# A change to a kernel

A Trainium2 kernel in raw Bass. Each change is traced through the code before it is run; then its result is given, and at the end why.

## The inputs

From the reference program:

~~~python
D_MODEL = 1024
BATCH = 1
SEQ = 128
DEPTH = 1
DEC_BATCH = 1
DEC_SEQ = 1024
PAST_LEN = 128
GRID_W = 64
CONV_WIDTH = D_MODEL // 2
MLSTM_HEADS = 4
MLSTM_DH = (D_MODEL // 2) // MLSTM_HEADS
MLSTM_W = MLSTM_HEADS * MLSTM_DH
MLSTM_CHUNK = 64
N_DIRS = 2
IN_COLS = 3 * CONV_WIDTH + 4 * MLSTM_W + 2 * N_DIRS * MLSTM_HEADS
PEER_HEADS = 8
PEER_DQ = 256
PEER_NKEYS = 128
PEER_N = PEER_NKEYS * PEER_NKEYS
PEER_TOPK = 16
PEER_BLOCK = 128
EPS = 1e-6
kernel_name = 'hymba_shortconv_bimlstm_peer_dit_step'
_drawn_inputs = setup_inputs
def setup_inputs(seed: int = 0) -> dict:
    key = jax.random.key(seed)
    ks = jax.random.split(key, 24)
    nrm = jax.random.normal
    D = D_MODEL
    f = jnp.float32
    return {
        'x_prompt': nrm(ks[0], (BATCH, SEQ, D), f),
        'x_sample': nrm(ks[1], (DEC_BATCH, DEC_SEQ, D), f),
        'state_C': 0.5 * nrm(ks[2], (DEC_BATCH, DEPTH, N_DIRS, MLSTM_HEADS, MLSTM_DH, MLSTM_DH), f),
        'state_n': 0.5 * nrm(ks[3], (DEC_BATCH, DEPTH, N_DIRS, MLSTM_HEADS, MLSTM_DH), f),
        'state_m': nrm(ks[4], (DEC_BATCH, DEPTH, N_DIRS, MLSTM_HEADS), f),
        'c': nrm(ks[5], (DEC_BATCH, D), f),
        'c_ctx': nrm(ks[6], (D,), f),
        'w_ada': 0.5 * D ** -0.5 * nrm(ks[7], (DEPTH, D, 6 * D), f),
        'b_ada': 0.01 * nrm(ks[8], (DEPTH, 6 * D), f),
        'g_norm1': 1.0 + 0.01 * nrm(ks[9], (DEPTH, D), f),
        'w_in': D ** -0.5 * nrm(ks[10], (DEPTH, D, IN_COLS), f),
        'b_igate': 0.1 * nrm(ks[11], (DEPTH, N_DIRS, MLSTM_HEADS), f),
        'b_fgate': 3.0 + 0.1 * nrm(ks[12], (DEPTH, N_DIRS, MLSTM_HEADS), f),
        'conv_w': 3.0 ** -0.5 * nrm(ks[13], (DEPTH, 3, CONV_WIDTH), f),
        'conv_b': 0.01 * nrm(ks[14], (DEPTH, CONV_WIDTH), f),
        'g_mlstm': 1.0 + 0.01 * nrm(ks[15], (DEPTH, MLSTM_HEADS, MLSTM_DH), f),
        'w_out': D ** -0.5 * nrm(ks[16], (DEPTH, D, D), f),
        'g_norm2': 1.0 + 0.01 * nrm(ks[17], (DEPTH, D), f),
        'peer_wq': D ** -0.5 * nrm(ks[18], (DEPTH, D, PEER_HEADS * PEER_DQ), f),
        'peer_k1': (PEER_DQ // 2) ** -0.5 * nrm(ks[19], (DEPTH, PEER_NKEYS, PEER_DQ // 2), f),
        'peer_k2': (PEER_DQ // 2) ** -0.5 * nrm(ks[20], (DEPTH, PEER_NKEYS, PEER_DQ // 2), f),
        'peer_u': D ** -0.5 * nrm(ks[21], (DEPTH, PEER_N, D), f),
        'peer_v': 0.3 * nrm(ks[22], (DEPTH, PEER_N, D), f),
        'g_final': 1.0 + 0.01 * nrm(ks[23], (D,), f),
    }
def setup_inputs(seed=0):
    import zlib
    import numpy as np
    out = dict(_drawn_inputs(seed))
    spreads = {}
    factors = {'state_C': 33.956,
     'state_n': 51.495,
     'state_m': 22.08,
     'g_norm1': 2.841,
     'conv_b': 44.738,
     'g_mlstm': 64.0,
     'g_norm2': 60.64,
     'g_final': 32.042}
    for name, (base, spread) in spreads.items():
        noise = np.random.default_rng([zlib.crc32(name.encode()), seed]).standard_normal(out[name].shape)
        drawn = base * np.exp(spread * noise) if base else spread * noise
        out[name] = __import__('jax').numpy.asarray(drawn.astype(out[name].dtype))
    for name, factor in factors.items():
        out[name] = (out[name] * factor).astype(out[name].dtype)
    return out
~~~

## The kernel

This version passes the check below. Parts that the changes do not touch are left out, as marked.

~~~python
from contextlib import ExitStack
import concourse.bass as bass
from concourse import mybir
ALU = mybir.AluOpType
ACT = mybir.ActivationFunctionType
F32 = mybir.dt.float32
U32 = mybir.dt.uint32
X = mybir.AxisListType.X
P = 128
D = 1024
KC = D // P
NT = 9
TOK = NT * P
BANK = 512
HEADS = 4
DH = 128
GRID = 64
PH = 8
TOPK = 16
KEYS = 128
EPS = 1e-6
LOW = -1.0e30
# ... lines 23 to 29 stand in the diff
def carry_wait(nc, t, engine):
    spot = t["carry"]
# ... lines 32 to 34 left out
        return nc.gpsimd.tensor_tensor(spot[:, 1:2], t["ident"][:, 0:1], t["ident"][:, 0:1], ALU.add)
    else:
        nc.vector.memset(spot[:, 2:3], 0.0)
def modulation_stage(nc, ctx, t, ident, hT, room, gates, g_in, started):
# ... lines 39 to 43 left out
    with ExitStack() as own:
        def sb(name, shape):
            return own.enter_context(nc.sbuf_tensor(name, shape, F32))
        def psum(name, shape):
            return own.enter_context(nc.psum_tensor(name, shape, F32))
        def sem(name):
            return ctx.enter_context(nc.semaphore(name))
# ... lines 51 to 54 left out
        g1, gain, shift = sb("g1", [P, KC]), sb("gain", [P, KC, 2]), sb("shift", [P, KC, 2])
# ... lines 56 to 58 left out
        cond_in, bias_in, g1_in = sem("cond_in"), sem("bias_in"), sem("g1_in")
# ... lines 60 to 65 stand in the diff
        mod_out = sem("mod_out")
# ... lines 67 to 93 left out
                for tensor, name in zip(gates, ("w_gate", "b_gate", "m0")):
# ... lines 95 to 224 left out
def mod_vector(t, cond, v):
    return t["mod"][cond, v * D:(v + 1) * D].partition_broadcast(P)
def context_stage(nc, ctx, t, ident, hT, gates, s, room, cx, og0, cg0):
    W = DH + 1
    HD = HEADS * DH
    NL = NT - 1
    ORDER = (3, 2, 1, 0)
    wg, gb, m0 = gates
    w, qT, kT, vT = s["w"], s["qT"], s["kT"], s["vT"]
    times, cols, masks, select = s["times"], s["cols"], s["masks"], s["select"]
    conv, gm = s["conv"], s["gm"]
    h2 = s["ch2"]
    with ExitStack() as own:
        def sb(name, shape, dt=F32):
            return own.enter_context(nc.sbuf_tensor(name, shape, dt))
        def psum(name, shape):
            return own.enter_context(nc.psum_tensor(name, shape, F32))
        def sem(name):
            return ctx.enter_context(nc.semaphore(name))
# ... lines 244 to 250 left out
        x1, gate1, gain, shift = (slab[:, (KC + j) * D:(KC + j + 1) * D] for j in range(4))
# ... lines 252 to 261 left out
        new, tmp = sb("new", [P, 2, HEADS, W]), sb("ctx_tmp", [P, HEADS, P])
# ... lines 263 to 271 left out
        best, pos = sb("ctx_best", [P, TOPK]), sb("ctx_pos", [P, TOPK], U32)
        where, picked = sb("ctx_where", [P, 2, TOPK], U32), sb("ctx_picked", [P, 2, TOPK])
# ... lines 274 to 280 stand in the diff
            return four[:, b].rearrange("p (h n) -> p h n", h=HEADS)
        def wide(b):
            return four[:, b:b + 2, 0:2 * W].rearrange("p b (h n) -> p b h n", h=2)
        def pairs(a):
# ... lines 285 to 290 stand in the diff
        sides_done, sides_taken = sem("c_sides_done"), sem("c_sides_taken")
        spread, argued, exped = sem("c_spread"), sem("c_argued"), sem("c_exped")
        weighted, ready = sem("c_weighted"), sem("c_ready")
        kv_done, kv_taken, num_done, num_taken = sem("c_kv_done"), sem("c_kv_taken"), sem("c_num_done"), sem("c_num_taken")
        h_meansq, h_rooted, h_ready, h_turned = sem("c_h_meansq"), sem("c_h_rooted"), sem("c_h_ready"), sem("c_h_turned")
        cat_ready, mixed, mix_read = sem("c_cat_ready"), sem("c_mixed"), sem("c_mix_read")
# ... lines 297 to 300 left out
        s_done, s_copied, sc_read = sem("c_s_done"), sem("c_s_copied"), sem("c_sc_read")
# ... lines 302 to 307 stand in the diff
                for n, h in enumerate(ORDER):
                    for kind in range(KINDS):
                        if n:
                            sp.wait_ge(kind_used, (n - 1) * KINDS + kind + 1)
                        sp.dma_start(w[:, kind], t["w_in"][h, kind]).then_inc(w_in[kind], 16)
                    if n == 0:
                        sp.dma_start(conv[:], t["conv"]).then_inc(small_in, 16)
# ... lines 315 to 326 left out
                for d in range(2):
                    sp.wait_ge(kv_taken, d + 1)
                    sp.dma_start(t["new_C"][d].rearrange("h k v -> k h v"), new[:, d, :, 0:DH]).then_inc(state_out, 16)
                    for h in range(HEADS):
                        sp.dma_start(t["new_n"][d, h], new[:, d, h, DH:W]).then_inc(state_out, 16)
                sp.wait_ge(mixed, 1)
                for h in range(PH):
                    if h >= 4:
                        sp.wait_ge(q_done, h - 3)
                    sp.dma_start(wq[:, h % 4], t["wq"][:, :, h * 2 * P:(h + 1) * 2 * P]).then_inc(wq_in[h % 4], 16)
# ... lines 337 to 343 stand in the diff
                nc.gpsimd.memset(vtok[:, :, DH:W], 1.0)
# ... lines 345 to 361 left out
                for k in range(cx["early"]):
# ... lines 363 to 365 left out
                    ).then_inc(cx["rows_in"][k], 16)
# ... lines 367 to 377 stand in the diff
                    for kind in range(KINDS):
                        pe.wait_ge(w_in[kind], 16 * n + 16)
                        for k in range(KC):
# ... lines 381 to 386 stand in the diff
                    for b, kind in ((0, K), (1, V)):
# ... lines 388 to 393 left out
                def project_half(n, kind, half):
                    if n >= 2:
                        pe.wait_ge(first_taken, n - 1)
                    a, b = half * BANK, (half + 1) * BANK
                    for k in range(KC):
                        last = nc.tensor.matmul(pp[n % 2][:, a:b], w[:, kind, k, :], hT[:, k, P + a:P + b],
                                                start=(k == 0), stop=(k == KC - 1))
                    last.then_inc(first_done, 1)
                def project_first(n, kind):
                    for half in range(2):
                        project_half(n, kind, half)
# ... lines 405 to 412 left out
                def numerators(d):
                    pe.wait_ge(ready, d + 1)
                    pe.wait_ge(num_taken, d + 1)
                    for h in range(HEADS):
                        last = nc.tensor.matmul(wide(0)[:, h // 2, h % 2], seen[:, d, h], vtok[:, h], start=True,
# ... lines 418 to 424 stand in the diff
                        for c in range(NT):
                            at = ((d * 2 + kind) * NT + c) * HEADS
# ... lines 427 to 430 left out
                for d in range(2):
# ... lines 432 to 435 left out
                    last.then_inc(spread, 1)
                pe.wait_ge(sides_taken, 3)
                pe.wait_ge(cols_ready, 1)
                outer(0)
# ... lines 440 to 446 stand in the diff
                    last = nc.tensor.transpose(heads(2)[:, h], hsum[:, h], ident[:])
# ... lines 448 to 450 left out
                pe.wait_ge(wo_in, 32)
                for a in range(2):
                    for k in range(KC):
# ... lines 454 to 460 stand in the diff
                                               h2[:, k * P:(k + 1) * P], ident[:])
# ... lines 462 to 484 left out
                for h in range(PH):
                    if h + 1 < PH:
# ... lines 487 to 497 stand in the diff
                    act.wait_ge(g_args, d + 1)
                    for at, a, b in DECAY_PARTS:
                        row = times[at:at + HEADS, d, 0:b - a]
# ... lines 501 to 514 left out
                nc.scalar.copy(t["carry"][:, 0:1], ident[:, 0:1]).then_inc(g_log, 1)
# ... lines 516 to 521 left out
# ... lines 522 to 529 stand in the diff
                nc.scalar.activation(flat_cols[:, :, 0], by_kind[:, :, 0], ACT.Copy, scale=-1.0)
                nc.scalar.copy(flat_cols[:, :, 1], by_kind[:, :, 1]).then_inc(cols_ready, 1)
# ... lines 532 to 557 left out
                def soften(h):
                    act.wait_ge(chosen, h + 1)
                    nc.scalar.activation(ex[:, h], best[:], ACT.Exp, bias=neg_best[:],
                                         accum_out=z[:, h:h + 1]).then_inc(softened, 1)
                take_query(0)
                for h in range(PH):
                    if h + 1 < PH:
# ... lines 565 to 586 stand in the diff
                dve.drain()
# ... lines 588 to 597 stand in the diff
# ... lines 598 to 786 left out
BODY = ["ktok", "og", "vtok", "s", "u0", "a0", "cg", "kv0", "xg", "num0", "k", "a1", "u1", "bg", "kv1", "q",
# ... lines 788 to 795 left out
    at = (h, BODY.index(name))
    return [(g, x) for g, x in JOBS if (g, BODY.index(x)) <= at]
def job_done(h, name):
    return len(jobs_until(h, name))
# ... lines 800 to 805 left out
def mixer_stage(nc, ctx, t, ident, hT, s, cx, wo, gfin, wo_in):
    W = DH + 1
    NL = NT - 1
# ... lines 809 to 812 left out
    with ExitStack() as own:
        def sb(name, shape):
            return own.enter_context(nc.sbuf_tensor(name, shape, F32))
        def sem(name):
# ... lines 817 to 828 stand in the diff
# ... lines 829 to 831 left out
        mixed = sb("mixed_rows", [P, 2, NL * P])
        dot, gelu, wt, rz = sb("c_dot", [P, PH * TOPK]), sb("c_gelu", [P, PH * TOPK]), cx["wt"], sb("c_rz", [P, PH])
        acc = cx["acc"]
# ... lines 835 to 841 stand in the diff
        V_PICKS = sum(map(sum, BESIDE)) - PICKS
        cx["v_done"] = V_PICKS
        cx["begun"] = min(PICKS + V_PICKS + RS, 2 * PICKS)
        c_rows_in, c_read, c_gelued = cx["rows_in"], cx["read"], sem("c_gelued")
        jobs_done, free = sem("jobs_done"), [sem("region_free0"), sem("region_free1")]
        masked, den_ready, squared = sem("masked"), sem("den_ready"), sem("h_squared")
# ... lines 848 to 858 stand in the diff
            return reg(name)[:, 0:NL * P]
# ... lines 860 to 866 left out
        with nc.Block() as block:
            @block.sync
            def _(sp):
                def load_w(h, name):
                    sp.dma_start(w[:, PROJ[name]], t["w_in"][h, PROJ[name]]).then_inc(w_in[PROJ[name]], 16)
# ... lines 872 to 881 stand in the diff
                        if name in PROJ and to < HEADS and not (name in HANDED_ON and h == HEADS - 1):
                            sp.wait_ge(jobs_done, job_done(h, name))
                            load_w(to, name)
                        if name == "bg" and h == HEADS - 1:
                            sp.wait_ge(jobs_done, job_done(h, "bg"))
# ... lines 887 to 898 stand in the diff
                            sp.wait_ge(jobs_done, job_done(h, "num0"))
                            sp.dma_start(states[:, NL - 1], t["state"][1, h]).then_inc(state_in[1], 16)
# ... lines 901 to 908 stand in the diff
                    nc.gpsimd.memset(t["junk"][:, r:r + 1], 1.0).then_inc(free[r], 1)
                nc.gpsimd.memset(vtok[:, :, DH:W], 1.0)
                pool.drain()
                for d in range(2):
                    nc.gpsimd.memset(t["junk"][:, 2 + d:3 + d], 1.0).then_inc(mixed_out[d], 16)
# ... lines 914 to 930 left out
            def _(pe):
# ... lines 932 to 939 left out
                def mix_first(a, ks):
                    for k in ks:
                        nc.tensor.matmul(mix0[:, a * BANK:(a + 1) * BANK], cat0[:, k, :],
                                         wo[:, k, a * BANK:(a + 1) * BANK], start=(k == 0),
                                         stop=(k == 2 * HEADS - 1))
                def body(h):
# ... lines 946 to 968 left out
                    def spread(parts, name, d):
                        take(f"{name}{d}")
                        for at, a, b in parts:
                            first = max(a, P)
                            last = nc.tensor.matmul(reg(f"{name}{d}")[:, first - P:b - P], select[at:at + HEADS, h],
                                                    times[at:at + HEADS, d, first - a:b - a], start=True, stop=True)
                        last.then_inc(jobs_done, 1)
# ... lines 976 to 1008 left out
# ... lines 1009 to 1016 stand in the diff
                        last = nc.tensor.transpose(tiles("hT")[:, c], hsum[:, c, :], ident[:])
                    last.then_inc(jobs_done, 1)
                    if h < HEADS - 1:
# ... lines 1020 to 1027 stand in the diff
                pe.wait_ge(mixed_out[0], 16)
# ... lines 1029 to 1031 left out
            def _(act):
                EVICT = {"q": (qT, float(DH) ** -0.5), "k": (kT, 1.0), "v": (vT, 1.0)}
                def body(h):
# ... lines 1035 to 1048 left out
                    def exps(d):
# ... lines 1050 to 1058 left out
                        for c in range(NL):
                            last = nc.scalar.activation(kw[:, c, :], ktok[:, c, :], ACT.Copy,
# ... lines 1061 to 1066 stand in the diff
                            last = nc.scalar.activation(out[:, c, :], wide_at(f"num{d}", c)[:, 0:DH], ACT.Copy,
                                                        scale=den[:, 1, c:c + 1])
                        last.then_inc(free[region_of(f"num{d}")], 1)
                    def squares():
                        act.wait_ge(combined, h + 1)
# ... lines 1072 to 1083 left out
                    act.wait_ge(ready, 2 * h + 2)
# ... lines 1085 to 1088 left out
                    nc.scalar.activation(den[:, 1, :], den[:, 0, :], ACT.Sqrt).then_inc(rooted, 1)
                    evict_next("v")
# ... lines 1091 to 1108 stand in the diff
                            nc.vector.tensor_tensor(by_head, by_head,
                                                    rz[:].unsqueeze(2).to_broadcast([P, PH, TOPK]), ALU.mult)
# ... lines 1111 to 1120 stand in the diff
                            dve.drain()
# ... lines 1122 to 1124 left out
                def body(h):
# ... lines 1126 to 1202 left out
                    dve.wait_ge(jobs_done, job_done(h, "hT"))
                    last = nc.vector.scalar_tensor_tensor(out=cat0[:, HEADS + h, :], in0=toks("hT")[:, 0:P],
                                                          scalar=gm[:, h:h + 1], in1=og[:, 0:P], op0=ALU.mult,
                                                          op1=ALU.mult)
# ... lines 1207 to 1219 stand in the diff
    NL = NT - 1
    RING = 8
    DIAG = 2
    UNIT = TOPK
# ... lines 1224 to 1231 left out
    with ExitStack() as own:
        def sb(name, shape, dt=F32):
            return own.enter_context(nc.sbuf_tensor(name, shape, dt))
        def psum(name, shape):
            return own.enter_context(nc.psum_tensor(name, shape, F32))
        def sem(name):
            return ctx.enter_context(nc.semaphore(name))
        wq = sb("wq", [P, KC, PH * 2 * P])
# ... lines 1240 to 1250 stand in the diff
        sc = qs
# ... lines 1252 to 1263 left out
        dot, gelu, wt = sb("dot", [P, 2, TOPK]), sb("gelu", [P, 2, TOPK]), sb("wt", [P, 2, TOPK])
# ... lines 1265 to 1267 left out
        acc = [banks[:, 0:2 * BANK], cx["acc"]]
        ps_q, ps_s = (banks[:, b * BANK:b * BANK + 2 * P].rearrange("p (s n) -> p s n", s=2) for b in (2, 5))
# ... lines 1270 to 1276 stand in the diff
        rows_in = [sem(f"rows_in{s}") for s in range(RING)]
# ... lines 1278 to 1280 left out
        diagonal, summed = sem("diagonal"), sem("summed")
# ... lines 1282 to 1306 stand in the diff
                        sp.dma_start(gate2[:], mod_vector(t, 1, 5)).then_inc(gate2_in, 16)
                    sp.wait_ge(y_ready, i + 1)
                    sp.dma_start(t["y"][i], x1[:]).then_inc(y_out, 16)
                    if i + 1 < NL:
                        sp.wait_ge(handed, i + 1)
                        sp.dma_start(next_x[:], t["x"][i + 2]).then_inc(x_in, 16)
# ... lines 1313 to 1316 left out
            def _(pool):
# ... lines 1318 to 1325 left out
                for i in range(NL):
                    for h in range(PH):
                        pool.wait_ge(chosen, i * PH + h + 1)
                        for k in range(UNIT):
# ... lines 1330 to 1337 stand in the diff
                                out=uv[:, k % RING, :], out_offset=None, in_=t["uv"],
# ... lines 1339 to 1414 left out
                def soften(i, h):
                    act.wait_ge(chosen, i * PH + (h + 1))
                    nc.scalar.activation(ex[:, h % 2], best[:], ACT.Exp, bias=low[:],
                                         accum_out=z[:, h % 2:h % 2 + 1]).then_inc(softened, 1)
# ... lines 1419 to 1462 left out
            def _(dve):
# ... lines 1464 to 1524 left out
                def residual(n, gate1):
                    if n:
# ... lines 1527 to 1533 stand in the diff
                                                   op0=ALU.mult, op1=ALU.add, accum_out=next_st[:, 0:1])
                    dve.drain()
                    nc.vector.tensor_scalar(next_st[:, 1:2], next_st[:, 0:1], 1.0 / D, EPS, ALU.mult, ALU.add)\
                        .then_inc(next_meansq, 1)
                def modulate(n, gain, shift):
                    dve.wait_ge(next_rooted, n + 1)
                    nc.vector.reciprocal(next_st[:, 3:4], next_st[:, 2:3])
                    dve.drain()
                    nc.vector.scalar_tensor_tensor(out=next_h[:], in0=next_x[:], scalar=next_st[:, 3:4], in1=gain,
                                                   op0=ALU.mult, op1=ALU.mult)
                    dve.drain()
                    nc.vector.tensor_tensor(next_h[:], next_h[:], shift, ALU.add).then_inc(normed, 1)
# ... lines 1546 to 1576 left out
                begun = PICKS + cx["v_done"]
# ... lines 1578 to 1593 stand in the diff
# ... lines 1594 to 1624 left out
def build(nc, t):
    with ExitStack() as ctx:
        def sb(name, shape):
            return ctx.enter_context(nc.sbuf_tensor(name, shape, F32))
        ident = sb("ident", [P, P])
        t["junk"], t["tock"], t["carry"] = sb("junk", [P, 8]), sb("tock", [P, 2]), sb("carry", [P, 3])
        t["ident"] = ident
        started = t["started"] = ctx.enter_context(nc.semaphore("started"))
        place = sb("hT_then_w_out", [P, KC * TOK])
        hT = place[:].rearrange("p (k n) -> p k n", k=KC)
        wo = place[:, 0:KC * D].rearrange("p (k n) -> p k n", k=KC)
# ... lines 1636 to 1641 stand in the diff
                return early.enter_context(nc.sbuf_tensor(name, shape, dt))
# ... lines 1643 to 1656 stand in the diff
                                    ("vT", [P, NL * P]), ("times", [P, 2, P + BANK]),
                                    ("cols", [P, 2, 2, NT, HEADS]), ("masks", [P, 2, P]), ("select", [P, HEADS, P]),
# ... lines 1659 to 1665 stand in the diff
                cx["banks"] = early.enter_context(nc.psum_tensor("banks", [P, 6 * BANK], F32))[:]
                mixer_stage(nc, ctx, t, ident, hT, s, cx, wo, gfin, wo_in)
            peer_stage(nc, ctx, t, ident, room, cx, wo, gfin, wo_in)
def layouts(i):
    import numpy as np
    a = {k: np.asarray(v) for k, v in i.items()}
    w_in = a["w_in"][0]
    def spread(g):
        wide = np.zeros(g.shape[:-1] + (32,), g.dtype)
        wide[..., :HEADS] = g
        return wide.reshape(g.shape[:-2] + (P,))
    out = {
        "x": np.concatenate([a["x_prompt"].reshape(1, P, D), a["x_sample"].reshape(NT - 1, P, D)]),
        "cond": np.stack([a["c_ctx"], a["c"][0]]).reshape(2, KC, P).transpose(2, 1, 0),
        "w_ada": a["w_ada"][0].reshape(KC, P, 12, 512).transpose(2, 1, 0, 3),
# ... lines 1681 to 1687 stand in the diff
        "conv": np.concatenate([a["conv_w"][0], a["conv_b"]]).reshape(4, 4, P).transpose(2, 1, 0),
# ... lines 1689 to 1712 left out
~~~

## The check

Each version is built for the chip and then run in the instruction-level simulator with its race detector on. The run must end, and the outputs must be finite and agree with the reference within bounds. A version can fail by a data race, a semaphore race, a deadlock, NaN or inf, wrong values, a read of memory that it has not written, or a refusal by the build. The simulator fills memory that was never written with NaN and refuses most reads of bytes that still belong to an earlier tile.

## Change 1, to the kernel above

~~~diff
--- before.py
+++ after.py
@@ -23,7 +23,9 @@
 DROPPED = -3.0e38
 KINDS = 7
 CG, XG, BG, Q, K, V, OG = range(KINDS)
-SPANS = [(0, 512), (512, 1024), (1024, TOK)]
+GATES = 4 * HEADS
+THIRDS = 3
+THIRD = TOK // THIRDS
 NEG_U_PARTS = ((0, 0, P + BANK), (32, P + BANK, TOK))
 DECAY_PARTS = ((64, 0, P + BANK), (96, P + BANK, TOK))
 TIME_ROWS = (0, 32, 64, 96)
@@ -60,6 +62,7 @@
         piece_in = t["piece_in"] = [sem(f"piece_in{j}") for j in range(SLOTS)]
         x_in = t["x_in"] = [sem(f"x_in{i}") for i in range(NT)]
         mod_zeroed, ps_zeroed, silu_done = sem("mod_zeroed"), sem("ps_zeroed"), sem("silu_done")
+        t["ps_zeroed"] = ps_zeroed
         piece_used, biased, columns_done = sem("piece_used"), sem("biased"), sem("columns_done")
         gain_ready, meansq, rooted, scaled = sem("gain_ready"), sem("meansq"), sem("rooted"), sem("scaled")
         turned, low_evicted, high_evicted = sem("turned"), sem("low_evicted"), sem("high_evicted")
@@ -274,7 +277,9 @@
         iota, neg_best = sb("ctx_iota", [P, TOPK]), sb("ctx_neg_best", [P, 1])
         ex, z, expert = s["cex"], s["cz"], s["cexpert"]
         four = psum("ctx_four", [P, 4, BANK])
-        gp = four[:].rearrange("p b n -> p (b n)")[:, 0:3 * BANK]
+        gate_sums = four[:, 3, 0:THIRD]
+        raw = tmp[:].rearrange("p h n -> p (h n)")[:, 0:THIRD]
+        RAW_ROWS = 32 * (THIRDS - 1) + GATES
         ps_cols = four[:, 3]
         pp = [psum(f"ctx_pp{j}", [P, 2 * BANK]) for j in range(2)]
         def heads(b):
@@ -285,6 +290,7 @@
             return a.rearrange("p (b h) n -> p b h n", b=2)
         w_in = s["w_in"]
         kind_used, head_taken = sem("c_kind_used"), sem("c_head_taken")
+        g_raw, g_kept, sums_zeroed = sem("g_raw"), sem("g_kept"), t["ps_zeroed"]
         g_proj, g_forget, g_log, g_args = sem("g_proj"), sem("g_forget"), sem("g_log"), sem("g_args")
         g_exp, g_turned, cols_ready, gp_taken = sem("g_exp"), sem("g_turned"), sem("cols_ready"), sem("gp_taken")
         consts, small_in, wo_in, vec_in = sem("c_consts"), sem("c_small_in"), sem("c_wo_in"), sem("c_vec_in")
@@ -302,6 +308,7 @@
         chosen, softened = sem("c_chosen"), sem("c_softened")
         first_done, first_taken = sem("c_first_done"), sem("c_first_taken")
         state_out = sem("c_state_out")
+        late, late_in = t["late"], t["x_in"][0]
         with nc.Block() as block:
             @block.sync
             def _(sp):
@@ -337,7 +344,11 @@
                     if h == 3:
                         sp.wait_ge(normed, 1)
                         sp.dma_start(t["x1c"], x1).then_inc(state_out, 16)
+                for vector, v in (("gain", 4), ("gate1", 2), ("shift", 3)):
+                    sp.dma_start(late[vector][:], mod_vector(t, 1, v)).then_inc(late_in, 16)
+                sp.dma_start(late["next_x"][:], t["g_norm2"].partition_broadcast(P)).then_inc(late_in, 16)
                 sp.wait_ge(state_out, 16 * 12)
+                sp.wait_ge(late_in, 16 + 64)
             @block.gpsimd
             def _(pool):
                 nc.gpsimd.memset(select[:], 1.0)
@@ -367,11 +378,22 @@
             @block.tensor
             def _(pe):
                 pe.wait_ge(t["g_in"], 48)
-                for a, b in SPANS:
-                    for k in range(KC):
-                        last = nc.tensor.matmul(gp[:, a:b], wg[:, k, :], hT[:, k, a:b], start=(k == 0),
+                pe.wait_ge(sums_zeroed, 3 + 1)
+                for k in range(KC):
+                    for j in range(THIRDS):
+                        last = nc.tensor.matmul(gate_sums[32 * j:32 * j + GATES], wg[:, k, :],
+                                                hT[:, k, j * THIRD:(j + 1) * THIRD], start=(k == 0),
                                                 stop=(k == KC - 1))
-                last.then_inc(g_proj, 1)
+                last.then_inc(g_raw, 1)
+                def spread_gates():
+                    pe.wait_ge(g_kept, 1)
+                    for j in range(THIRDS):
+                        rows = slice(32 * j, 32 * j + GATES)
+                        for kind in range(4):
+                            first = 32 * j + HEADS * kind
+                            last = nc.tensor.matmul(four[32 * kind:32 * kind + HEADS, j, 0:THIRD],
+                                                    ident[rows, first:first + HEADS], raw[rows], start=True, stop=True)
+                    last.then_inc(g_proj, 1)
                 for n in range(HEADS):
                     if n >= 2:
                         pe.wait_ge(head_taken, n - 1)
@@ -381,6 +403,8 @@
                             last = nc.tensor.matmul(pp[n % 2][:, kind * P:(kind + 1) * P], w[:, kind, k, :],
                                                     hT[:, k, 0:P], start=(k == 0), stop=(k == KC - 1))
                         last.then_inc(kind_used, 1)
+                        if (n, kind) == (0, 0):
+                            spread_gates()
                 def sides():
                     pe.wait_ge(gp_taken, 1)
                     pe.wait_ge(head_taken, HEADS)
@@ -418,7 +442,6 @@
                                                 stop=True)
                     last.then_inc(num_done, 1)
                 sides()
-                project_first(0, Q)
                 pe.wait_ge(g_exp, 2)
                 for d in range(2):
                     for kind, src in enumerate((gmb, em)):
@@ -440,7 +463,7 @@
                 numerators(0)
                 outer(1)
                 numerators(1)
-                project_half(1, V, 0)
+                project_half(0, V, 0)
                 pe.wait_ge(h_ready, 1)
                 pe.wait_ge(kv_taken, 2)
                 for h in range(HEADS):
@@ -454,7 +477,7 @@
                         last = nc.tensor.matmul(four[:, a], cat[:, k, :], wo[:, k, a * BANK:(a + 1) * BANK],
                                                 start=(k == 0), stop=(k == KC - 1))
                 last.then_inc(mixed, 1)
-                project_half(1, V, 1)
+                project_half(0, V, 1)
                 pe.wait_ge(normed, 1)
                 for k in range(KC):
                     last = nc.tensor.transpose(four[:, 2 + k // 4, (k % 4) * P:(k % 4 + 1) * P],
@@ -487,11 +510,12 @@
                         query(h + 1)
                     score(h)
                     if h == 2:
-                        project_first(2, K)
+                        project_first(1, K)
                     if h == 4:
-                        project_first(3, OG)
+                        project_first(2, OG)
                     if h == 6:
-                        project_first(4, CG)
+                        project_first(3, CG)
+                project_first(4, Q)
             @block.scalar
             def _(act):
                 def gate_exps(d):
@@ -522,8 +546,6 @@
                 for b, out in ((0, ktok), (1, vtok[:, :, 0:DH]), (2, sT)):
                     act.wait_ge(sides_done, b + 1)
                     nc.scalar.copy(out, heads(b)).then_inc(sides_taken, 1)
-                act.wait_ge(first_done, 2)
-                nc.scalar.activation(qT[:], pp[0][:], ACT.Copy, scale=float(DH) ** -0.5).then_inc(first_taken, 1)
                 act.wait_ge(g_turned, 1)
                 by_kind = ps_cols[:, 0:16 * NT].rearrange("p (a b n) -> p a b n", a=2, b=2)
                 flat_cols = cols[:].rearrange("p a b c h -> p a b (c h)")
@@ -565,22 +587,25 @@
                         take_query(h + 1)
                     take_scores(h)
                     if h == 0:
+                        act.wait_ge(first_done, 2)
+                        nc.scalar.copy(vT[:], pp[0][:]).then_inc(first_taken, 1)
+                    if h == 4:
                         act.wait_ge(first_done, 4)
-                        nc.scalar.copy(vT[:], pp[1][:]).then_inc(first_taken, 1)
-                    if h == 4:
-                        act.wait_ge(first_done, 6)
-                        nc.scalar.copy(kT[:], pp[0][:]).then_inc(first_taken, 1)
+                        nc.scalar.copy(kT[:], pp[1][:]).then_inc(first_taken, 1)
                     if h == 6:
                         act.wait_ge(q_done, 5)
-                        act.wait_ge(first_done, 8)
-                        nc.scalar.activation(og0, pp[1][:], ACT.Sigmoid).then_inc(first_taken, 1)
+                        act.wait_ge(first_done, 6)
+                        nc.scalar.activation(og0, pp[0][:], ACT.Sigmoid).then_inc(first_taken, 1)
                     if h:
                         soften(h - 1)
+                act.wait_ge(first_done, 8)
+                nc.scalar.copy(cg0, pp[1][:]).then_inc(first_taken, 1)
+                soften(PH - 1)
                 act.wait_ge(first_done, 10)
-                nc.scalar.copy(cg0, pp[0][:]).then_inc(first_taken, 1)
-                soften(PH - 1)
+                nc.scalar.activation(qT[:], pp[0][:], ACT.Copy, scale=float(DH) ** -0.5).then_inc(first_taken, 1)
             @block.vector
             def _(dve):
+                nc.vector.memset(gate_sums, 0.0).then_inc(sums_zeroed, 1)
                 nc.vector.memset(keep, 1.0)
                 nc.vector.memset(low, 0.0)
                 nc.vector.memset(ends[:], 0.0)
@@ -588,10 +613,14 @@
                 nc.vector.memset(chunks(keep)[:, :, 0:1], 0.0)
                 nc.vector.memset(chunks(low)[:, :, 0:1], LOW)
                 dve.wait_ge(t["g_in"], 48)
+                dve.wait_ge(g_raw, 1)
+                nc.vector.tensor_copy(raw[0:RAW_ROWS], gate_sums[0:RAW_ROWS]).then_inc(g_kept, 1)
                 dve.wait_ge(g_proj, 1)
                 for n, out in ((2, gf[0]), (3, gf[1]), (0, gi[0]), (1, gi[1])):
                     at = 32 * n
-                    last = nc.vector.tensor_scalar(out, gp[at:at + HEADS, 0:TOK], gb[at:at + HEADS, :], None, ALU.add)
+                    last = nc.vector.tensor_scalar(out.rearrange("h (j n) -> h j n", j=THIRDS),
+                                                   four[at:at + HEADS, 0:THIRDS, 0:THIRD], gb[at:at + HEADS, :], None,
+                                                   ALU.add)
                     if n == 3:
                         dve.drain()
                         nc.vector.memset(t["carry"][:, 2:3], 0.0).then_inc(g_forget, 1)
@@ -817,12 +846,12 @@
             return ctx.enter_context(nc.semaphore(name))
         w, qT, kT, vT = s["w"], s["qT"], s["kT"], s["vT"]
         times, cols, masks, select = s["times"], s["cols"], s["masks"], s["select"]
-        conv, gm, ring = s["conv"], s["gm"], cx["ring"]
+        conv, gm, ring, late = s["conv"], s["gm"], cx["ring"], t["late"]
         by_tile = lambda a: a.rearrange("p (c n) -> p c n", c=NL)
         og, u = cx["spare"][0], cx["spare"][1]
         ktok, sT, qa, kw, hsum = (by_tile(a) for a in cx["spare"][2:7])
         vtok = sb("vtok", [P, NL, W])
-        sT_back = sb("sT_back", [P, NL, P])
+        sT_back = by_tile(s["ch2"][:])
         seen = sb("seen", [P, NL, P])
         states = sb("states", [P, NL, W])
         num = sb("num", [P, NL, P])
@@ -835,7 +864,7 @@
         region = [cx["banks"][:, 3 * r * BANK:3 * (r + 1) * BANK] for r in range(2)]
         mix0 = region[1][:, 0:2 * BANK]
         cat0 = s["cat0"]
-        cat0_ready, vec0_in, gfin_in = t["started"], t["x_in"][0], t["x_in"][2]
+        cat0_ready, gfin_in = t["started"], t["x_in"][2]
         w_in = s["w_in"]
         RS = cx["slots"]
         PICKS = PH * TOPK
@@ -848,11 +877,13 @@
         weighted, ready = sem("k_weighted"), sem("seen_ready")
         h_ready, rooted = sem("h_ready"), sem("h_rooted")
         meansq, state_in = sem("h_meansq"), [sem("state_in0"), sem("state_in1")]
-        combined = sem("combined")
-        mixed_out = [sem("conv_out"), sem("mlstm_out")]
+        combined, gained = sem("combined"), sem("gained")
+        mixed_out = cx["mixed_out"] = [sem("conv_out"), sem("mlstm_out")]
         def wait_evicted(eng, h, name):
             r, value = evicted(h, name)
             eng.wait_ge(free[r], value)
+        def mixed_rows(h, g):
+            return cx["spare"][4] if (h, g) == (HEADS - 1, 1) else mixed[:, g]
         def reg(name):
             return region[region_of(name)]
         def toks(name):
@@ -872,10 +903,12 @@
                 def store_mixed(h, g, name):
                     wait_evicted(sp, h, name)
                     sp.dma_start(t["cat"][:, :, g * HEADS + h, :].rearrange("n p c -> p n c"),
-                                 mixed[:, g].rearrange("p (n c) -> p n c", n=NL)).then_inc(mixed_out[g], 16)
+                                 mixed_rows(h, g).rearrange("p (n c) -> p n c", n=NL)).then_inc(mixed_out[g], 16)
                 sp.dma_start(states[:, 0], t["state"][0, 0]).then_inc(state_in[0], 16)
                 for name in HANDED_ON:
                     load_w(1, name)
+                sp.wait_ge(gained, 1)
+                sp.dma_start(late["next_x"][:], t["x"][1]).then_inc(t["x_in"][0], 16)
                 for h in range(HEADS):
                     for name in BODY:
                         to = h + (2 if name in HANDED_ON else 1)
@@ -887,12 +920,7 @@
                             for a in range(2):
                                 sp.dma_start(wo[:, :, a * BANK:(a + 1) * BANK],
                                              t["w_out"][:, :, a * BANK:(a + 1) * BANK]).then_inc(wo_in[a], 16)
-                            sp.wait_ge(ready, 2 * HEADS)
-                            for vector, v in (("gate1", 2), ("gain", 4), ("shift", 3)):
-                                sp.dma_start(cx[vector], mod_vector(t, 1, v)).then_inc(vec0_in, 16)
                             sp.dma_start(gfin, t["g_final"].partition_broadcast(P)).then_inc(gfin_in, 16)
-                            sp.wait_ge(jobs_done, job_done(h, "num1"))
-                            sp.dma_start(cx["g2_first"], t["g_norm2"].partition_broadcast(P)).then_inc(vec0_in, 16)
                         if name in ("bg", "hT"):
                             store_mixed(h, int(name == "hT"), name)
                         if name == "num0":
@@ -901,8 +929,7 @@
                         elif name == "num1" and h < HEADS - 1:
                             sp.wait_ge(jobs_done, job_done(h, "num1"))
                             sp.dma_start(states[:, 0], t["state"][0, h + 1]).then_inc(state_in[0], 16)
-                for d in range(2):
-                    sp.wait_ge(mixed_out[d], 16 + 16 * HEADS)
+                sp.wait_ge(mixed_out[0], 16 + 16 * HEADS)
             @block.gpsimd
             def _(pool):
                 for r in range(2):
@@ -1009,8 +1036,9 @@
                     known = range(2 * HEADS - 1)
                     if h == HEADS - 1:
                         wait_evicted(pe, h, "bg")
-                        pe.wait_ge(wo_in[0], 16)
-                        mix_first(0, known)
+                        for a in range(2):
+                            pe.wait_ge(wo_in[a], 16)
+                            mix_first(a, known)
                     pe.wait_ge(h_ready, h + 1)
                     take("hT")
                     for c in range(NL):
@@ -1020,8 +1048,6 @@
                         for name in HANDED_ON:
                             wait_evicted(pe, h, name)
                     else:
-                        pe.wait_ge(wo_in[1], 16)
-                        mix_first(1, known)
                         pe.wait_ge(cat0_ready, 2)
                         for a in range(2):
                             mix_first(a, [2 * HEADS - 1])
@@ -1061,6 +1087,8 @@
                                                         scale=seen[:, c, end:end + 1])
                         last.then_inc(weighted, 1)
                     def divide(d):
+                        if d:
+                            nc.scalar.activation(t["carry"][:, 0:1], ident[:, 0:1], ACT.Sqrt)
                         act.wait_ge(den_ready, h * 2 + (d + 1))
                         out = num if d else hsum
                         for c in range(NL):
@@ -1091,18 +1119,20 @@
                 def context_gelu():
                     act.wait_ge(c_read, PICKS)
                     nc.scalar.activation(gelu[:], dot[:], ACT.Gelu).then_inc(c_gelued, 1)
+                nc.scalar.copy(acc[:], s["ch2"][:]).then_inc(c_gelued, 1)
                 for h in range(HEADS):
                     body(h)
             @block.vector
             def _(dve):
-                nc.vector.memset(acc[:], 0.0)
                 nc.vector.tensor_copy(cx["v_expert"], s["cexpert"][:, 1])
+                nc.vector.scalar_tensor_tensor(out=late["gain"][:], in0=late["gain"][:], scalar=1.0,
+                                               in1=late["next_x"][:], op0=ALU.add, op1=ALU.mult).then_inc(gained, 1)
                 done = [0]
                 def context(until):
                     for k in range(done[0], until):
                         if k == PICKS:
                             nc.vector.reciprocal(rz[:], s["cz"][:])
-                            dve.wait_ge(c_gelued, 1)
+                            dve.wait_ge(c_gelued, 2)
                             nc.vector.tensor_tensor(wt, gelu[:], s["cex"][:].rearrange("p h k -> p (h k)"), ALU.mult)
                             dve.drain()
                             by_head = wt.rearrange("p (h k) -> p h k", h=PH)
@@ -1111,10 +1141,15 @@
                             dve.drain()
                         dve.wait_ge(c_rows_in[k % RS], 16 * (k // RS + 1))
                         row = ring[k % RS]
+                        if k == 0:
+                            dve.wait_ge(c_gelued, 1)
                         if k < PICKS:
-                            nc.vector.tensor_tensor_reduce(out=row, in0=row, in1=s["ch2"][:], scale=1.0, scalar=0.0,
+                            nc.vector.tensor_tensor_reduce(out=row, in0=row, in1=acc[:], scale=1.0, scalar=0.0,
                                                            op0=ALU.mult, op1=ALU.add,
                                                            accum_out=dot[:, k:k + 1]).then_inc(c_read, 1)
+                        elif k == PICKS:
+                            nc.vector.tensor_scalar(acc[:], row, wt[:, 0:1], None, ALU.mult).then_inc(c_read, 1)
+                            dve.drain()
                         else:
                             nc.vector.scalar_tensor_tensor(out=acc[:], in0=row, scalar=wt[:, k - PICKS:k - PICKS + 1],
                                                            in1=acc[:], op0=ALU.mult, op1=ALU.add).then_inc(c_read, 1)
@@ -1207,13 +1242,9 @@
                     if h == HEADS - 1:
                         last.then_inc(cat0_ready, 1)
                     dve.wait_ge(mixed_out[1], h * 16 + 16)
-                    nc.vector.scalar_tensor_tensor(out=mixed[:, 1], in0=toks("hT"), scalar=gm[:, h:h + 1],
+                    nc.vector.scalar_tensor_tensor(out=mixed_rows(h, 1), in0=toks("hT"), scalar=gm[:, h:h + 1],
                                                    in1=og, op0=ALU.mult, op1=ALU.mult)\
                         .then_inc(free[region_of("hT")], 1)
-                    if h == HEADS - 1:
-                        dve.wait_ge(vec0_in, 16 + 64)
-                        nc.vector.scalar_tensor_tensor(out=cx["gain"], in0=cx["gain"], scalar=1.0, in1=cx["g2_first"],
-                                                       op0=ALU.add, op1=ALU.mult)
                 for h in range(HEADS):
                     body(h)
 def peer_stage(nc, ctx, t, ident, room, cx, wo, gfin, wo_in):
@@ -1240,11 +1271,11 @@
         keys = sb("keys", [P, 2, KEYS])
         uv = room.rearrange("p (s n) -> p s n", s=RING)
         h2, h2T, x1 = sb("h2", [P, D]), sb("h2T", [P, KC, P]), sb("x1", [P, D])
-        next_x, next_h = sb("next_x", [P, D]), sb("next_h", [P, D])
+        late = t["late"]
+        next_x, next_h = late["next_x"], sb("next_h", [P, D])
         cat = next_h[:].rearrange("p (k n) -> p k n", k=KC)
-        gate1, gain, shift = sb("gate1", [P, D]), sb("gain2", [P, D]), sb("shift2", [P, D])
+        gate1, gain, shift = late["gate1"], late["gain"], late["shift"]
         gate2 = sb("gate2", [P, D])
-        g2 = cx["g2"]
         c_ring, c_rows_in, c_read, c_wt = cx["ring"], cx["rows_in"], cx["read"], cx["wt"]
         PICKS, C_SLOTS = PH * TOPK, cx["slots"]
         qs = sb("qs", [P, 2, P])
@@ -1270,7 +1301,6 @@
         mix = banks[:, 3 * BANK:5 * BANK]
         ps_t = mix
         first_in, fixed_in = sem("first_in"), sem("fixed_in")
-        latent_in = sem("latent_in")
         x_in, cat_in, gate2_in = sem("next_x_in"), sem("cat_in"), sem("gate2_in")
         mixed, mix_read, next_meansq, next_rooted = sem("mixed"), sem("mix_read"), sem("n_meansq"), sem("n_rooted")
         normed, turned, h2T_ready, handed = sem("h2_ready"), sem("h2_turned"), sem("h2T_ready"), sem("handed")
@@ -1282,25 +1312,22 @@
         acc_read = sem("acc_read")
         p_meansq, p_rooted, y_ready, y_out = sem("p_meansq"), sem("p_rooted"), sem("y_ready"), sem("y_out")
         c_x1_in, copied, iota_ready = t["x_in"][1], sem("h2_copied"), sem("iota_ready")
-        gained = sem("gained")
         U_T = PH * UNIT
         G_T = PH * GROUPS
         with nc.Block() as block:
             @block.sync
             def _(sp):
-                sp.dma_start(next_x[:], t["x"][1]).then_inc(x_in, 16)
                 sp.dma_start(wq[:, :, 0:2 * P], t["wq"][:, :, 0:2 * P]).then_inc(first_in, 16)
                 sp.dma_start(keys[:], t["keys"]).then_inc(first_in, 16)
                 sp.dma_start(wq[:, :, 2 * P:], t["wq"][:, :, 2 * P:]).then_inc(fixed_in, 16)
                 sp.dma_start(gate2[:], mod_vector(t, 0, 5)).then_inc(gate2_in, 16)
                 sp.dma_start(x1[:], t["x1c"]).then_inc(c_x1_in, 16)
-                sp.dma_start(g2, t["g_norm2"].partition_broadcast(P)).then_inc(latent_in, 16)
-                for vector, v in ((gate1, 2), (gain, 4), (shift, 3)):
-                    sp.dma_start(vector[:], mod_vector(t, 1, v)).then_inc(latent_in, 16)
                 for i in range(NL):
                     if i + 1 < NL:
                         sp.wait_ge(turned, i + 1)
                         sp.wait_ge(copied, i + 1)
+                        if i == 0:
+                            sp.wait_ge(cx["mixed_out"][1], 16 + 16 * HEADS)
                         sp.dma_start(cat, t["cat"][i + 1]).then_inc(cat_in, 16)
                     if i == 0:
                         sp.wait_ge(acc_read, 1)
@@ -1330,8 +1357,8 @@
                             row = i * U_T + h * UNIT + k
                             if row == 2:
                                 pool.wait_ge(c_read, 2 * PICKS)
-                            if row == 6:
-                                pool.wait_ge(gained, 1)
+                            if row == 5:
+                                pool.wait_ge(cx["mixed_out"][1], 16 + 16 * HEADS)
                             if row >= RING:
                                 pool.wait_ge(summed, row - RING + 1)
                             nc.gpsimd.indirect_dma_start(
@@ -1527,7 +1554,10 @@
                         dve.wait_ge(mixed, n * 2)
                     nc.vector.tensor_tensor(next_h[:], mix[:], gate1, ALU.mult).then_inc(mix_read, 1)
                     dve.drain()
-                    dve.wait_ge(x_in, n * 16 + 16)
+                    if n:
+                        dve.wait_ge(x_in, n * 16)
+                    else:
+                        dve.wait_ge(t["x_in"][0], 16 + 64 + 16)
                     nc.vector.tensor_tensor(next_x[:], next_x[:], next_h[:], ALU.add)
                     dve.drain()
                     nc.vector.tensor_tensor_reduce(out=next_h[:], in0=next_x[:], in1=next_x[:], scale=1.0, scalar=0.0,
@@ -1578,16 +1608,12 @@
                 dve.wait_ge(iota_ready, 1)
                 dve.wait_ge(t["x_in"][2], 32)
                 context(begun, begun + BESIDE_MIX)
-                residual(0, cx["gate1"])
-                modulate(0, cx["gain"], cx["shift"])
+                residual(0, gate1[:])
+                modulate(0, gain[:], shift[:])
                 context(begun + BESIDE_MIX, begun + BESIDE_MIX + BESIDE_QUERY)
                 CHOICE = (choose_halves, choose_sums, choose_experts)
                 for step in CHOICE:
                     step(0, 0)
-                dve.wait_ge(latent_in, 4 * 16)
-                nc.vector.scalar_tensor_tensor(out=gain[:], in0=gain[:], scalar=1.0, in1=g2, op0=ALU.add,
-                                               op1=ALU.mult).then_inc(gained, 1)
-                dve.drain()
                 context(begun + BESIDE_MIX + BESIDE_QUERY, 2 * PICKS)
                 for i in range(NL):
                     nc.vector.tensor_copy(h2[:], next_h[:]).then_inc(copied, 1)
@@ -1636,6 +1662,7 @@
         gfin = place[:, KC * D:(KC + 1) * D]
         wo_in = [ctx.enter_context(nc.semaphore(f"wo_in{a}")) for a in range(2)]
         NL = NT - 1
+        t["late"] = {name: sb(f"late_{name}", [P, D]) for name in ("gate1", "gain", "shift", "next_x")}
         t["g_in"] = ctx.enter_context(nc.semaphore("g_in"))
         with ExitStack() as early:
             def shared(name, shape, dt=F32):
@@ -1643,14 +1670,13 @@
             room = shared("room", [P, 16 * D])[:]
             rows = room.rearrange("p (r n) -> p r n", n=D)
             cx = {"ring": [rows[:, r] for r in (8, 9, 13, 14, 4, 5, 6, 7)], "slots": 8, "early": 4, "spare": [rows[:, r] for r in (0, 1, 2, 3, 10, 11, 12)],
-                 "g2": rows[:, 12], "v_expert": rows[:, 15, 0:P].bitcast(U32),
+                 "v_expert": rows[:, 15, 0:P].bitcast(U32),
                  "wt": rows[:, 15, P:2 * P],
-                 "gate1": rows[:, 1], "gain": rows[:, 2], "shift": rows[:, 3], "g2_first": rows[:, 10],
                  "rows_in": [ctx.enter_context(nc.semaphore(f"c_rows_in{j}")) for j in range(8)],
                  "read": ctx.enter_context(nc.semaphore("c_read"))}
             with ExitStack() as both:
                 gates = [both.enter_context(nc.sbuf_tensor(name, shape, F32))
-                         for name, shape in (("wg", [P, KC, P]), ("gb", [P, 1]), ("m0", [HEADS, 2]))]
+                         for name, shape in (("wg", [P, KC, GATES]), ("gb", [P, 1]), ("m0", [HEADS, 2]))]
                 modulation_stage(nc, ctx, t, ident, hT, room, gates, t["g_in"], started)
                 s = {"w_in": [ctx.enter_context(nc.semaphore(f"w_in{k}")) for k in range(KINDS)]}
                 for name, shape in (("w", [P, KINDS, KC, P]), ("qT", [P, NL * P]), ("kT", [P, NL * P]),
@@ -1659,7 +1685,7 @@
                                     ("conv", [P, HEADS, 4]), ("gm", [P, HEADS]), ("ch2", [P, D]),
                                     ("cex", [P, PH, TOPK]), ("cz", [P, PH])):
                     s[name] = both.enter_context(nc.sbuf_tensor(name, shape, F32))
-                s["cat0"] = gates[0]
+                s["cat0"] = both.enter_context(nc.sbuf_tensor("cat0", [P, KC, P], F32))
                 s["cexpert"] = both.enter_context(nc.sbuf_tensor("cexpert", [P, 2, PH * TOPK], U32))
                 context_stage(nc, ctx, t, ident, hT, gates, s, room, cx, *cx["spare"][0:2])
                 cx["acc"] = early.enter_context(nc.psum_tensor("acc", [P, D], F32))
@@ -1681,7 +1707,7 @@
         "b_ada": a["b_ada"][0],
         "g_norm1": a["g_norm1"][0].reshape(KC, P).T, "g_norm2": a["g_norm2"][0], "g_final": a["g_final"],
         "w_in": w_in[:, :3584].reshape(KC, P, KINDS, HEADS, P)[:, :, [1, 2, 0, 3, 4, 5, 6]].transpose(3, 2, 1, 0, 4),
-        "w_gate": spread(w_in[:, 3584:].reshape(KC, P, 4, HEADS)).transpose(1, 0, 2),
+        "w_gate": w_in[:, 3584:].reshape(KC, P, GATES).transpose(1, 0, 2),
         "b_gate": spread(np.stack([a["b_igate"][0], a["b_fgate"][0]]).reshape(4, HEADS))[:, None],
         "m0": a["state_m"][0, 0].T,
         "state": np.concatenate([a["state_C"][0, 0], a["state_n"][0, 0][..., None]], axis=-1),
~~~

### Trace

1. The hunks in order.
- Constants: `SPANS` goes; `GATES`=16, `THIRDS`=3, `THIRD`=384 come.
- Modulation: `t["ps_zeroed"]` exports a semaphore.
- Context: `gate_sums` = bank 3 of `four`, columns 0:384; `raw` views `tmp`; new semaphores `g_raw`, `g_kept`; sync loads four `late` tiles on `x_in[0]`.
- Context PE: gate sums accumulate in three row groups, then `spread_gates`; `project_first` is reordered (V, K, OG, CG, Q).
- Context ACT and DVE: evictions reordered; a memset of `gate_sums`; a copy to `raw`.
- Mixer: `sT_back` moves onto `ch2`; `acc` holds a copy of `ch2`; the last mLSTM output goes to `spare[4]`; `late` replaces the `cx` vectors; `mixed_out[1]` is waited for in the peer stage.
- Peer: `late` tiles, waits at row 5 and on `cat`, no second gain.
- Build and layouts: `late` tiles, a 16-wide `wg`, a separate `cat0`.

2. Gate matmuls. Output `gate_sums[32*j:32*j+16]` for j=0,1,2 starts at partitions 0, 32, 64, one quadrant each, 384 fp32 columns = 1536 B in bank 3. The k-outer loop keeps three groups open in one bank. Does one group's start clear another's bits? The Trainium skill's PSUM page puts the zero region at bank × written quadrants, so different quadrants are independent. All have K=128 and share one row tile. Operand shapes: `wg[:, k, :]` is [128,16], `hT` is [128,384]. 3*384 = 1152 = TOK. Correct.

3. Who writes rows 16..31 and 48..63 of `gate_sums`? RAW_ROWS = 64+16 = 80. `nc.vector.memset(gate_sums, 0.0)` covers all 128 partitions before the matmuls, ordered by `pe.wait_ge(sums_zeroed, 3 + 1)`. The semaphore is `ps_zeroed`, previously reaching some value in modulation; those increments are left out, and 3 is the printed count. If DVE did them all, the value 4 needs the new memset. The copy reads 80 rows, all written. Start partition 0 with 80 rows is fine.

4. `spread_gates`. For j, rows 32j..32j+16; lhsT `ident[rows, first:first+4]` is [16,4], rhs `raw[rows]` is [16,384]; output partitions 32*kind..+4 in bank j. first = 32j+4*kind, so the identity picks raw row 32j+4kind+m. Value = gate column kind*4+m, matching the `(4, HEADS)` layout. Rows start at 0, 32, 64 for the row tile, and kind up to 96 for the column tile. Different row tiles j write different banks j, so the rule against two row tiles writing one bank is kept: bank 0 gets row tile 0, bank 1 tile 1, bank 2 tile 2.
The bank reads: `four[at:at+4, 0:3, 0:384]` is [4,3,384], and the output is viewed h (j n). j=2 covers columns 768..1151. Consistent. Does bank 3 stay unread by PE? `spread_gates` touches banks 0..2 only.

5. Is `raw` free? `tmp` is [P,4,128] = 512 columns, and 384 fit. Its other uses come later on DVE or elsewhere, after g_forget and the scans; the PE read of `raw` ends at g_proj, which DVE waits on. GpSimd users of `tmp` are unseen. The printed name is an ordinary scratch.
`g_kept` waits: DVE waits g_raw, PE issues after (n,kind)=(0,0), which waits on `w_in[0]` only. No cycle: DVE needs g_raw, which PE gives first. PE's pp writes use other banks.

6. The later use of bank 3 by PE. `ps_cols = four[:, 3]` is transposed into after `g_exp`, downstream of the DVE copy. `sides()` uses heads(0..2) after `gp_taken`, signalled after the DVE reads. Closed.

7. first_done/first_taken. The projection order: index0 V half at buffer pp[0], index1 K in pp[1], index2 OG pp[0], index3 CG pp[1], index4 Q pp[0]. Each gives two increments: 2, 4, 6, 8, 10.
PE waits: n=2 waits first_taken 1, n=3 waits 2, n=4 waits 3. ACT: h=0 waits 2, vT from pp[0]; h=4 waits 4, kT pp[1]; h=6 waits 6, og0 from pp[0]; after the loop 8, cg0 pp[1]; then 10, qT pp[0]. Matched.
When does PE do K? At h==2; ACT at h=4 needs it. OG at h==4 waits first_taken 1 from ACT h=0. CG at h==6 waits first_taken 2, produced by ACT at h=4. PE h=6: query(7), score(6), then CG. ACT at h=4 takes query 5 and scores 4 first, needing PE's query(5), score(4), all earlier. Q, after h=7, waits first_taken 3 from ACT h=6, which needs first_done 6, already given at PE h=4. Then CG at h=6 gives 8. PE score(7) depends on ACT's h=6, which takes query 7 before the og0 eviction. Closed.
Is pp[0] free for V at `project_half(0, V, 0)`? The kv heads in pp[n % 2] end with head_taken; `sides` waits `head_taken, HEADS`, covering it. Old index 0 did the same right after `sides`. But are pp[0] or pp[1] used between by `outer` or by queries and scores? Old index 1 wrote pp[1] at this place and pp[0] held Q from early on until ACT's read, long before queries. Does query use pp? The condition `act.wait_ge(q_done, 5)` at h=6 before og0 concerns `room` space. Old K (index 2) wrote pp[0] at h=2 while V sat in pp[1] until ACT h=0; now V sits in pp[0] through this window and K in pp[1]. Old contents after h=2: pp[0] busy from h=2, pp[1] from the numerators. New: pp[0] from the numerators, pp[1] from h=2. Lines between that might use pp[0] are left out: `outer(d)`. `kv_done` and `kv_taken` need a home for [P,4,129] = 2 banks, and `wide(b)` in `four` takes pairs of banks; `wide(0)` is the numerators, `wide(2)` a natural home for outer. Queries and scores can sit in `four`. Old Q filled pp[0] before `outer(0)` and was taken at ACT before `g_turned`, so pp[0] was protected only until then. The printed lines show no pp use outside projections.

8. Weights. V's use is at `w[:, kind]`; sync reloads w only through n<4, and the last head in ORDER is 0, so w holds head 0. Mixer's `load_w(1, name)` for HANDED_ON starts after the block. Q in w read last in the PE stream, inside the block. Good. hT is read by Q at the end: is hT/`place` overwritten by wo in context? The context's `wo` is a separate load into... `wo_in` 32 is waited inside, and projections of K, OG, CG already read hT at h=6 in the old code. Closed. What does qT alias? It is its own tile, now written late; its readers are in the mixer.

9. Late loads. `late_in` = x_in[0]: previous 16 from modulation, then 4*16 = 64, waited `16+64` by SP. Mixer DVE reads `late["gain"]`, `late["next_x"]` after the block barrier; formula (gain+1)*g_norm2. It incs `gained`; SP waits, then reloads next_x: x_in[0] reaches 96. DVE in residual(0) waits 16+64+16 = 96. For n≥1 `x_in` (next_x_in) waits n*16: first such DMA after `handed` 1 gives 16; n=1 waits 16. Good. `modulate(0)` uses `gain[:]` after many instructions.
Does mod_vector order v=4 gain, 2 gate1, 3 shift hold? Matches the old use. `t["mod"]` was written in modulation with waits.

10. `ch2` into `acc`. ACT `copy(acc, ch2)` writes [P,1024] fp32 PSUM over two banks; increments c_gelued to 1. DVE at k==0 waits c_gelued 1; gelu raises it to 2, waited at k==PICKS. DVE's `tensor_tensor_reduce` takes in0=row SBUF, in1=acc PSUM: one PSUM input, legal. `acc` is `psum_tensor`, so `acc[:]`; `cx["acc"]` unchanged.
At k==PICKS acc is written fresh by `tensor_scalar(acc, row, wt[:,0:1])`: right without zeroing. The prior dot reads of acc are on the same DVE; the write at k=128 comes after `reciprocal`, products and drains. Drain follows. Good.
PSUM bank collisions: ACT copy to acc at start against DVE: DVE touches acc only after the wait. `banks` six banks + acc two = 8.

11. `sT_back` = by_tile(ch2). ch2 is read only by ACT's first copy in the mixer. Who writes `sT_back`? Its writer lines are left out; the name suggests the transposed s for the backward direction, written by ACT, DVE or Pool after `s` jobs. If ACT writes, copy's read and the later write need a wait or an explicit drain between them. If DVE writes sT_back, its context work in body(0) may start with context picks that wait c_gelued 1 at k=0. If Pool (masked multiply) does, it would need a signal downstream of ACT's copy. `masked` and `jobs_done` alone do not show which engine writes it. DVE body starts with context(...) or is preceded by an ACT eviction (k, q evictions follow ACT's copy in program order), and `s` requires qT/kT: for h=0 these came from context. Still `BODY` starts "ktok","og","vtok","s". The s job may follow ktok evicted by ACT via free waits. Likely DVE runs context picks before; the first k==0 pick waits. Is ch2 shape [P,D] = 1024 = 8*128: fits.

12. `mixed_rows(3,1)` = spare[4] = rows 10's index: spare rows (0,1,2,3,10,11,12), so spare[4] = row 10, which is `qa` (spare[2:7] = ktok 2, sT 3, qa 10, kw 11, hsum 12). qa's last reader for h=3 is the num matmuls, before hT. DVE writes at the end after waiting jobs_done hT. PE num1 finished before (PE in order, and hT follows). Good. The DVE wait `mixed_out[1], h*16+16` remains, 64 at h=3.
SP stores from row 10 without waiting at block end; total mixed_out[1] = 16+64 = 80. The peer waits 80: SP before `cat` load, and Pool at row 5. uv = room as (s n) with RING=8 and n = 2D: slot s covers rows 2s, 2s+1; row 10 is slot 5. Row 5 waits 80. Rows 0..4 cover 0..9: c_ring has rows 8,9,13,14,4,5,6,7; slot 2 = rows 4,5 waits c_read 256; ok. Slots 0 and 1 = rows 0..3: formerly gate1/gain/shift lived in rows 1,2,3 — now freed. Slot 6 = rows 12,13, formerly g2 with `gained`; gone. Slot 7 = 14,15.

13. Why `mixed` otherwise: it is own-scope SBUF in the mixer, freed at stage end. SP waits only mixed_out[0] there, and group 1 at h=3 uses spare[4], so no freed tile is in flight; h=2's group-1 store was awaited by DVE at 64. Good. The DRAM `t["cat"]` first read is cat[1] at i=0 guarded by 80; tile 0 uses cat0.

14. wo ordering: mix_first(1, known) moves before hT's `take`. mix0 = region 1 banks 0,1. Previously `mix_first(1)` ran after the hT transposes. `wait_evicted(pe, h, "bg")` frees region 1 if bg lies there; mix_first(0) already wrote bank 0 there under that wait. bg occupies both banks and its eviction covers both. hT is in region 0 then, since mix0 bank 0 survived it. wo_in[1] load is issued by SP beside wo_in[0], not after an hT event. Closed. SP's dropped `wait_ge(ready, 2*HEADS)` sat before row 1..3 loads only; gfin is at place[:, KC*D:], the same hT buffer as wo, guarded by the bg job wait; all projections must be done by then, as for wo.

15. ACT divide(1): `activation(carry[:,0:1], ident, Sqrt)` preloads a table. carry[:,0:1] is written by ACT only; Pool and DVE use columns 1, 2. Harmless.

16. `cat0` was gates[0], now a separate [P,KC,P] tile in `both`; scope `both` ends before peer? It was there before too. Space: late 16 KiB per partition, cat0 adds 4, wg shrinks 4→0.5 KiB during context and modulation. Modulation now bears late's 16 KiB minus 3.5. Context: old g with cat0 sharing 4; new 4.5+16. Mixer: +16.5−4 (sT_back). Peer: late replaces next_x, gate1, gain, shift, net 0. Totals for context and mixer cannot be formed, since omitted lines hold tiles. Visible context: place 36, room 64, w 28, qT/kT/vT 12, times 5, masks 1, select 2, ch2 4, cat0 4, late 16, ident 0.5, cexpert 1: about 174, plus `slab`(in room), new 4, tmp 2, wq, keys, vtok/ktok: wq 4 heads*8 KiB = 32 KiB if separate, but it may view room. Not decidable.

17. Weighing. Every traced hand-off closes: g_raw/g_kept, first_done, late_in 96, mixed_out 80. The riskiest new access is `sT_back` over `ch2`, with the ACT copy first in its queue and DVE's k==0 wait on `c_gelued`; second is SBUF space. The forecast is a pass, with some doubt over those unseen lines.

Verdict before the run: it passes the check (chance of passing: 71 in 100).

### Result

The version passed the check. It also gave the right result on a Trainium2 chip.

## Why change 1 passed

A near version failed with a data race:

~~~text
RaceCondition: Single-core race (core 0)
WRITE(next_h) without proper synchronization with prior op READ(mixed_rows) that updates conv_out to 80, but this WRITE only waited on conv_out >= 64. The prior op is SDMA packets on HWDGE queue of SP (qSPDynamicHW) engines 0,1,2,3,4,5,6,7,8,9,10,11,12,13,14,15 (#135 on engine 0).
Prior Instruction I-2411 :  SP DMACopy wait:S[region_free1]>=34 out=[dt.float32@scratch_cat_set+384:[[1024, 128], [131072, 8], [1, 128]]] in=[dt.float32@mixed_rows_set:[[2048, 128], [128, 8], [1, 128]]] queue=qSPDynamicHW mode=Copy oob_is_err=True cce_op=AluOpType.bypass single_packet=False ant_dge_precooked=True  update:S[conv_out]+=16
[cut]
~~~

From that version to this one:

~~~diff
--- before.py
+++ after.py
@@ -883,4 +883,6 @@
             r, value = evicted(h, name)
             eng.wait_ge(free[r], value)
+        def mixed_rows(h, g):
+            return cx["spare"][4] if (h, g) == (HEADS - 1, 1) else mixed[:, g]
         def reg(name):
             return region[region_of(name)]
@@ -902,5 +904,5 @@
                     wait_evicted(sp, h, name)
                     sp.dma_start(t["cat"][:, :, g * HEADS + h, :].rearrange("n p c -> p n c"),
-                                 mixed[:, g].rearrange("p (n c) -> p n c", n=NL)).then_inc(mixed_out[g], 16)
+                                 mixed_rows(h, g).rearrange("p (n c) -> p n c", n=NL)).then_inc(mixed_out[g], 16)
                 sp.dma_start(states[:, 0], t["state"][0, 0]).then_inc(state_in[0], 16)
                 for name in HANDED_ON:
@@ -928,4 +930,5 @@
                             sp.wait_ge(jobs_done, job_done(h, "num1"))
                             sp.dma_start(states[:, 0], t["state"][0, h + 1]).then_inc(state_in[0], 16)
+                sp.wait_ge(mixed_out[0], 16 + 16 * HEADS)
             @block.gpsimd
             def _(pool):
@@ -1240,5 +1243,5 @@
                         last.then_inc(cat0_ready, 1)
                     dve.wait_ge(mixed_out[1], h * 16 + 16)
-                    nc.vector.scalar_tensor_tensor(out=mixed[:, 1], in0=toks("hT"), scalar=gm[:, h:h + 1],
+                    nc.vector.scalar_tensor_tensor(out=mixed_rows(h, 1), in0=toks("hT"), scalar=gm[:, h:h + 1],
                                                    in1=og, op0=ALU.mult, op1=ALU.mult)\
                         .then_inc(free[region_of("hT")], 1)
@@ -1325,6 +1328,5 @@
                         sp.wait_ge(copied, i + 1)
                         if i == 0:
-                            for d in range(2):
-                                sp.wait_ge(cx["mixed_out"][d], 16 + 16 * HEADS)
+                            sp.wait_ge(cx["mixed_out"][1], 16 + 16 * HEADS)
                         sp.dma_start(cat, t["cat"][i + 1]).then_inc(cat_in, 16)
                     if i == 0:
@@ -1356,4 +1358,6 @@
                             if row == 2:
                                 pool.wait_ge(c_read, 2 * PICKS)
+                            if row == 5:
+                                pool.wait_ge(cx["mixed_out"][1], 16 + 16 * HEADS)
                             if row >= RING:
                                 pool.wait_ge(summed, row - RING + 1)
~~~

The place most easily broken is the end of `mixer_stage`. `mixed` belongs to that stage's own scope, and its bytes can become peer `next_h`. The change replaces the old final wait on both `mixed_out` semaphores with one on `mixed_out[0]`.

The near version lacked that line too and waited for both only before the first `cat` load. Its message names this: WRITE(next_h) had waited on conv_out >= 64, while SP's READ of `mixed_rows` raises it to 80. The write is likely `residual(0, ...)`, which no wait tied to the last convolution store.

Here `sp.wait_ge(mixed_out[0], 16 + 16 * HEADS)`, 80, closes the block for group 0. For group 1, head 3 writes and stores `cx["spare"][4]`, room row 10, which outlives the mixer. The earlier group 1 store from `mixed` is covered by `dve.wait_ge(mixed_out[1], h * 16 + 16)`, 64 at head 3. Row 10 lies in `uv` slot 5, so Pool waits for 80 at `row == 5`. SP waits for 80 before reading `t["cat"]`.

That the WRITE to `next_h` here needs the earlier DMA's full completion comes from the message; that only the full count means the data landed comes from the Trainium skill's DMA page.

The trace in hindsight. The forecast was right. Step 13 decided it: group 0 is waited for at 80, head 3's group 1 store leaves `mixed`, and the prior one is awaited at 64. Step 12 supplied the slot 5 guard.

Step 14 is false in "sat before row 1..3 loads only": the removed `sp.wait_ge(ready, 2*HEADS)` also stood before the `gfin` load. Its closing by the earlier `bg` wait still stands.

Steps 3, 5, 7, 11, 15 and 16 rested partly on left-out lines: the `ps_zeroed` increments, other uses of `tmp` and `pp`, the writer of `sT_back`, `carry_wait`, and the space total. The pass settles that the build found space and that the detector saw no race there; the right result on the chip is a separate observation.

To carry over. When a stage's closing wait on a DMA store is moved or dropped, check for each buffer the store reads whether its bytes are reused in the next stage, and find the full-count wait ahead of each first new write.
